# A change to a kernel

A Trainium2 kernel in Tile. Each change is traced through the code before it is run; then its result is given, and at the end why.

## The inputs

From the reference program:

~~~python
D_MODEL = 1024
BATCH = 1
SEQ = 1024
DEPTH = 2
GRID_W = 64
CTX_LEN = 256
HEAD_DIM = 64
GLA_HEADS = 4
NA_HEADS = 6
SWA_HEADS = 6
SWA_KV_HEADS = 2
GLA_W = GLA_HEADS * HEAD_DIM
NA_W = NA_HEADS * HEAD_DIM
SWA_W = SWA_HEADS * HEAD_DIM
SWA_KV_W = SWA_KV_HEADS * HEAD_DIM
MIX_WIDTH = GLA_W + NA_W + SWA_W
GLA_RANK = 16
GLA_TAU = 16.0
GLA_CHUNK = 64
NA_KH = 8
NA_KW = 16
NA_QW = 16
NA_CB = NA_KW + NA_QW
SWA_WINDOW = 128
SWA_BLOCK = 128
ROPE_THETA = 10000.0
NORM_EPS = 1e-6
D_FF = -(-8 * D_MODEL // (3 * 256)) * 256
IN_SPLITS = (GLA_W, GLA_W, GLA_W, GLA_W, GLA_RANK, GLA_RANK, NA_W, NA_W, NA_W, SWA_W, SWA_KV_W, SWA_KV_W)
IN_WIDTH = sum(IN_SPLITS)
kernel_name = 'hybrid_parallel_head_groups_dit'
_drawn_inputs = setup_inputs
def setup_inputs(seed: int = 0) -> dict:
    key = jax.random.key(seed)
    ks = jax.random.split(key, 24)
    f32 = jnp.float32
    D = D_MODEL
    def nrm(k, shape, s):
        return jax.random.normal(k, shape, f32) * s
    return {
        'x': nrm(ks[0], (BATCH, SEQ, D), 1.0),
        'c': nrm(ks[1], (BATCH, D), 1.0),
        'ctx': nrm(ks[2], (BATCH, CTX_LEN, D), 1.0),
        'c_ctx': nrm(ks[3], (D,), 1.0),
        'w_mod': nrm(ks[4], (DEPTH, D, 6 * D), 0.5 * D ** -0.5),
        'b_mod': nrm(ks[5], (DEPTH, 6 * D), 0.02),
        'norm_mix': 1.0 + nrm(ks[6], (DEPTH, D), 0.05),
        'norm_ffn': 1.0 + nrm(ks[7], (DEPTH, D), 0.05),
        'w_in': nrm(ks[8], (DEPTH, D, IN_WIDTH), D ** -0.5),
        'gla_wa2_f': nrm(ks[9], (DEPTH, GLA_RANK, GLA_W), GLA_RANK ** -0.5),
        'gla_ba_f': nrm(ks[10], (DEPTH, GLA_W), 0.5),
        'gla_wa2_b': nrm(ks[11], (DEPTH, GLA_RANK, GLA_W), GLA_RANK ** -0.5),
        'gla_ba_b': nrm(ks[12], (DEPTH, GLA_W), 0.5),
        'gla_norm': 1.0 + nrm(ks[13], (DEPTH, GLA_W), 0.05),
        'na_rpb': nrm(ks[14], (DEPTH, NA_HEADS, 2 * NA_KH - 1, 2 * NA_KW - 1), 0.1),
        'swa_sink': nrm(ks[15], (DEPTH, SWA_HEADS), 0.5),
        'w_out': nrm(ks[16], (DEPTH, MIX_WIDTH, D), MIX_WIDTH ** -0.5),
        'w_gate': nrm(ks[17], (DEPTH, D, D_FF), D ** -0.5),
        'w_up': nrm(ks[18], (DEPTH, D, D_FF), D ** -0.5),
        'w_down': nrm(ks[19], (DEPTH, D_FF, D), D_FF ** -0.5),
        'final_norm': 1.0 + nrm(ks[20], (D,), 0.05),
    }
def setup_inputs(seed=0):
    import zlib
    import numpy as np
    out = dict(_drawn_inputs(seed))
    spreads = {}
    factors = {'norm_mix': 3.772,
     'gla_wa2_f': 3.36,
     'gla_wa2_b': 3.295,
     'gla_norm': 7.884,
     'na_rpb': 8.0,
     'swa_sink': 8.0,
     'norm_ffn': 6.167}
    for name, (base, spread) in spreads.items():
        noise = np.random.default_rng([zlib.crc32(name.encode()), seed]).standard_normal(out[name].shape)
        drawn = base * np.exp(spread * noise) if base else spread * noise
        out[name] = jnp.asarray(drawn.astype(out[name].dtype))
    for name, factor in factors.items():
        out[name] = (out[name] * factor).astype(out[name].dtype)
    return out
~~~

## The kernel

This version passes the check below. Parts that the changes do not touch are left out, as marked.

~~~python
import math
from contextlib import ExitStack
import numpy as np
import concourse.bass as bass
import concourse.tile as tile
from concourse import mybir
from concourse.masks import make_identity
from concourse._compat import with_exitstack
F32 = mybir.dt.float32
F32R = mybir.dt.float32r
I32 = mybir.dt.int32
AF = mybir.ActivationFunctionType
ALU = mybir.AluOpType
AX = mybir.AxisListType
PSUM = bass.MemoryType.PSUM
DRAM = bass.MemoryType.DRAM
D = 1024
KD = 8
T = 1024
C = 256
N = T + C
DEPTH = 2
FF = 2816
NF = FF // 128
EPS = 1e-6
BIG = 1e30
B0, B1, BC = (0, 512), (512, 512), (1024, 256)
KR = (4, 16)
RP_H, RP_W = 23, 63
def host_constants():
# ... lines 31 to 52 left out
    s64, c64 = np.arange(64)[:, None], np.arange(64)[None, :]
    tri = np.zeros((2, 128, 128), f)
    for d in range(2):
        m = (s64 <= c64) if d == 0 else (s64 >= c64)
        for b in range(2):
            tri[d, 64 * b:64 * b + 64, 64 * b:64 * b + 64] = m
    bones = np.zeros((128, 2), f)
    bones[:64, 0] = 1.0 / 64
    bones[64:, 1] = 1.0 / 64
    sel = np.zeros((128, 4), f)
    for j in range(4):
        sel[32 * j, j] = 1.0
    zsel = np.zeros((112, 2), f)
    for b in (0, 56):
        zsel[b:b + 32, 0] = 1.0
# ... lines 68 to 70 left out
    return {
        "rope": np.ascontiguousarray(rope, f),
        "swam": swam,
        "nam": nam.reshape(2, 128, 1152),
        "tri": tri,
        "bones": bones,
        "zsel": zsel,
        "sel": sel,
    }
@with_exitstack
def hybrid_layers(ctx: ExitStack, tc: tile.TileContext, A, K, out):
    nc = tc.nc
    V, S, G, PE, SY = nc.vector, nc.scalar, nc.gpsimd, nc.tensor, nc.sync
    cst = ctx.enter_context(tc.tile_pool(name="cst", bufs=1))
    big = ctx.enter_context(tc.tile_pool(name="big", bufs=1))
    wp = ctx.enter_context(tc.tile_pool(name="wp", bufs=1))
    wk = ctx.enter_context(tc.tile_pool(name="wk", bufs=1))
    sm = ctx.enter_context(tc.tile_pool(name="sm", bufs=8))
    ps = ctx.enter_context(tc.tile_pool(name="ps", bufs=1, space=PSUM))
    dr = ctx.enter_context(tc.tile_pool(name="dr", bufs=1, space=DRAM))
    uid = [0]
    def nm(s):
        uid[0] += 1
        return f"{s}_{uid[0]}"
    def t_h(s, dt=F32R):
        return big.tile([128, N], dt, tag="h", name=nm(s), bufs=16)
    def t_s(s, dt=F32):
        return big.tile([128, N], dt, tag="s5", name=nm(s), bufs=9)
    def t_w2(s, shape=(128, 512), dt=F32):
        return wk.tile(list(shape), dt, tag="w2", name=nm(s), bufs=6)
    def t_ev(s):
        return wk.tile([128, 512], F32, tag="ev", name=nm(s), bufs=2)
    def t_p(s):
        return wk.tile([128, 640], F32, tag="p5", name=nm(s), bufs=4)
    def p_a(s):
        return ps.tile([128, 512], F32, tag="pa", name=nm(s), bufs=2)
    def p_b(s):
        return ps.tile([128, 512], F32, tag="pb", name=nm(s), bufs=3)
    def p_c(s):
        return ps.tile([128, 512], F32, tag="pc", name=nm(s), bufs=3)
    turn = [0]
    def either(f, g, s):
        turn[0] ^= 1
        return (f if turn[0] else g)(s)
    def small(s, w=1):
        return sm.tile([128, w], F32, tag=f"s{w}", name=nm(s), bufs=7)
    ident = cst.tile([128, 128], F32, name="ident")
    make_identity(nc, ident)
    ones = cst.tile([128, 128], F32, name="ones")
    G.memset(ones, 1.0)
    epsb = cst.tile([128, 1], F32, name="epsb")
    G.memset(epsb, EPS)
    rows = t_w2("rows", (128, 128))
    bmrows = t_w2("bmrows", (128, 128))
    G.memset(rows, 0.0)
# ... lines 126 to 134 left out
    pv = cst.tile([128, 64], F32, name="pv")
    bmT = cst.tile([128, 96], F32, name="bmT")
# ... lines 137 to 139 left out
    sT = cst.tile([128, KD, 32], F32, name="sT")
    G.memset(sT, 0.0)
    S.activation(sT[:, :, 0:2].rearrange("p k v -> p v k"), pp[:, 0:16].rearrange("p (v k) -> p v k", k=8), AF.Silu)
    V.tensor_copy(pv, pp[:, 0:64])
    V.tensor_copy(bmT, pp[:, 128:224])
    swam = cst.tile([128, 384], F32, name="swam")
    bones = cst.tile([128, 2], F32, name="bones")
    tri = cst.tile([128, 2, 128], F32, name="tri")
    zsel = cst.tile([112, 2], F32, name="zsel")
    sel = cst.tile([128, 4], F32, name="sel")
    SY.dma_start(sel, K["sel"])
    def load_constants():
        SY.dma_start(swam, K["swam"])
        SY.dma_start(bones, K["bones"])
        SY.dma_start(tri, K["tri"].rearrange("d p c -> p d c"))
        SY.dma_start(zsel, K["zsel"])
    modT = [cst.tile([128, 2, 48], F32, name=f"modT{l}") for l in range(DEPTH)]
    av = [cst.tile([128, 2, 2, 8], F32, name=f"av{l}") for l in range(DEPTH)]
    zs = [cst.tile([128, 112], F32, name=f"zs{i}") for i in range(2)]
# ... lines 159 to 162 left out
    fq = cst.tile([128, 40], F32, name="fq")
    wz = [None] * DEPTH
    nsink = [cst.tile([128, 6], F32, name=f"nsink{l}") for l in range(DEPTH)]
    qsc = cst.tile([128, 1], F32, name="qsc")
    G.memset(qsc[0:64], -0.125)
    G.memset(qsc[64:128], 1.0)
    xD = [dr.tile([128, KD, N], F32, name=f"xD{l}") for l in range(DEPTH)]
    yD = [[dr.tile([D, n], F32, name=f"yD{l}_{o}") for (o, n) in (B0, B1, BC)] for l in range(DEPTH)]
    vswD = [dr.tile([N, 128], F32, name=f"vswD{l}") for l in range(DEPTH)]
    vcD = [dr.tile([C, 384], F32, name=f"vcD{l}") for l in range(DEPTH)]
    vD = [dr.tile([T, 384], F32, name=f"vD{l}") for l in range(DEPTH)]
    naD = [[dr.tile([128, N], F32, name=f"naD{l}_{i}") for i in range(6)] for l in range(DEPTH)]
    swD = [[dr.tile([128, N], F32, name=f"swD{l}_{i}") for i in range(4)] for l in range(DEPTH)]
    sgD = [[dr.tile([128, N], F32, name=f"sgD{l}_{i}") for i in range(2)] for l in range(DEPTH)]
    laD = [[dr.tile([128, N], F32, name=f"laD{l}_{i}") for i in range(4)] for l in range(DEPTH)]
    rpD = [dr.tile([6, RP_H, RP_W], F32, name=f"rpD{l}") for l in range(DEPTH)]
    def t_raw(name, shape, dt=F32):
        return wp.tile(shape, dt, tag="wr", name=nm(name), bufs=2)
    def run(gen):
        for _ in gen:
            pass
    def merge(a, b, na, nb, drain=True):
        live = [True, True]
        while live[0] or (drain and live[1]):
            for i, (g, n) in enumerate(((a, na), (b, nb))):
                for _ in range(n):
                    if live[i]:
                        try:
                            r = next(g)
                        except StopIteration:
                            live[i] = False
                            break
                        yield r
    def seq(*gens):
        for g in gens:
            yield from g
    def split(raw, name, shape):
        h = wp.tile(shape, F32R, tag="wh", name=nm(name + "h"), bufs=4)
        S.activation(h, raw, AF.Copy)
        l = wp.tile(shape, F32R, tag="wl", name=nm(name + "l"), bufs=4)
        V.tensor_tensor(l, raw, h.bitcast(F32), ALU.subtract)
        return h, l
    def wcols(w, c0):
        r = t_raw("wr", [128, KD, 128])
        SY.dma_start(r, w[:, c0:c0 + 128].rearrange("(k p) f -> p k f", p=128))
        return split(r, "wc", [128, KD, 128])
    def wtok(w, pieces):
        width = sum(n for _, n in pieces)
        res = []
        for q in range(4):
            r = t_raw("wt", [128, 2, width])
            o = 0
            for c0, n in pieces:
                SY.dma_start(r[:, :, o:o + n],
                             w[256 * q:256 * q + 256, c0:c0 + n].rearrange("(k p) f -> p k f", p=128))
                o += n
            res.append(split(r, "wt", [128, 2, width]))
        return res
    def mod_vectors(l, w):
        for v in range(2):
            V.scalar_tensor_tensor(av[l][:, w, v], modT[l][:, v, 24 * w + 8:24 * w + 16], 1.0,
                                   pv[:, 16 + 16 * w + 8 * l:24 + 16 * w + 8 * l], ALU.add, ALU.mult)
    def modulation_first(l):
        acc = p_a("mod")
        for k in range(KD):
            ws = []
            for hf in range(2):
                r = t_h("wm", F32)
                (SY if hf else S).dma_start(r[:, 0:1024], A["w_mod"][l, k * 128:(k + 1) * 128,
                                                                     hf * 1024:hf * 1024 + 1024])
                ws.append(r)
            for j in range(4):
                PE.matmul(acc[32 * j:32 * j + 32, :], sT[:, k, :], ws[j // 2][:, (j % 2) * 512:(j % 2) * 512 + 512],
                          start=(k == 0), stop=(k == KD - 1), tile_position=(0, 32 * j))
        ev = t_w2("mev")
        V.tensor_copy(ev, acc)
        tp = p_a("modt")
        for i in range(4):
            PE.transpose(tp[:, i * 128:(i + 1) * 128], ev[:, i * 128:(i + 1) * 128], ident)
        for v in range(2):
            V.tensor_tensor(
                modT[l][:, v, 0:16].rearrange("p (j i) -> p j i", i=4),
                tp.rearrange("p (i j r) -> p j i r", i=4, r=32)[:, :, :, v],
                bmT[:, 48 * l:48 * l + 16].rearrange("p (j i) -> p j i", i=4),
                ALU.add)
        mod_vectors(l, 0)
    def modulation(l, u0, u1, alloc, bank):
        for u in range(u0, u1):
            mac = wk.tile([128, 128], F32, tag="mac", name=nm("mac"), bufs=1)
            for q in range(4):
                r = alloc()
                rv = r.rearrange("p (k f) -> p k f", k=2)
                SY.dma_start(rv, A["w_mod"][l, 256 * q:256 * q + 256, 512 * u:512 * u + 512]
                             .rearrange("(k p) f -> p k f", p=128))
                acc = bank("mod")
                for k in range(2):
                    for j in range(4):
                        PE.matmul(acc[32 * j:32 * j + 32, 0:128], sT[:, 2 * q + k, :], rv[:, k, 128 * j:128 * j + 128],
                                  start=(k == 0), stop=(k == 1), tile_position=(0, 32 * j))
                if q == 0:
                    V.tensor_copy(mac, acc[:, 0:128])
                else:
                    V.tensor_tensor(mac, mac, acc[:, 0:128], ALU.add)
                yield
            tp = bank("modt")
            PE.transpose(tp[:, 0:128], mac, ident)
            for v in range(2):
                V.tensor_tensor(modT[l][:, v, 4 * u:4 * u + 4],
                                tp[:, 0:128].rearrange("p (j r) -> p j r", r=32)[:, :, v],
                                bmT[:, 48 * l + 4 * u:48 * l + 4 * u + 4], ALU.add)
            if u == 3 or u == 9:
                mod_vectors(l, u // 6)
            yield
    def sumsq(x, o, n):
        ss = t_w2("ss")
        S.activation(ss[:, :n], x[0][:, o:o + n], AF.Square)
        for k in range(1, KD):
            sq = t_w2("sq")
            S.activation(sq[:, :n], x[k][:, o:o + n], AF.Square)
            V.tensor_tensor(ss[:, :n], ss[:, :n], sq[:, :n], ALU.add)
        return ss
    def rstd_block(x, o, n):
        ss = sumsq(x, o, n)
        m = n // 4
        pb = p_b("ssb")
        for j in range(n // 128):
            PE.matmul(pb[32 * j:32 * j + 32, 0:128], ones[:, 0:32], ss[:, 128 * j:128 * j + 128], start=True, stop=True,
                      tile_position=(0, 32 * j))
        rq = t_w2("rq", (128, 128))
        S.activation(rq[:m], pb[:m, 0:128], AF.Sqrt, bias=epsb[:m], scale=1.0 / D)
        V.reciprocal(rq[:m], rq[:m])
        pr = p_b("rsb")
        nt = n // 128
        rs = t_w2("rs")
        V.tensor_tensor(rs[:m, :n].rearrange("p (j t) -> p j t", t=128),
                        rq[:m].unsqueeze(1).to_broadcast([m, nt, 128]),
                        sel[:m, :nt].unsqueeze(2).to_broadcast([m, nt, 128]), ALU.mult)
        PE.matmul(pr[:, :n], ones[:m, :], rs[:m, :n], start=True, stop=True)
        rs = t_w2("rs")
        S.activation(rs[:, :n], pr[:, :n], AF.Copy)
        return rs
    def norm_block(l, which, x, hh, hl, blk):
        o, n = blk
        v = 1 if o == 1024 else 0
        rs = rstd_block(x, o, n)
        for k in range(KD):
            t = t_w2("nt")
            (G if k % 2 else V).tensor_tensor(t[:, :n], x[k][:, o:o + n], rs[:, :n], ALU.mult)
            a = av[l][:, which, v, k:k + 1]
            b = modT[l][:, v, 24 * which + k:24 * which + k + 1]
            V.tensor_scalar(t[:, :n], t[:, :n], a, b, ALU.mult, ALU.add)
            S.activation(hh[k][:, o:o + n], t[:, :n], AF.Copy)
            V.tensor_tensor(hl[k][:, o:o + n], t[:, :n], hh[k][:, o:o + n].bitcast(F32), ALU.subtract)
            yield
    def proj_T(w, hh, hl, blk, pt):
        o, n = blk
        wh, wl = w
        for k in range(KD):
            for i, (a, b) in enumerate(((wh, hh), (wh, hl), (wl, hh))):
                PE.matmul(pt[:, :n], a[:, k, :], b[k][:, o:o + n],
                          start=(k == 0 and i == 0), stop=(k == KD - 1 and i == 2))
    def proj_tok(ws, hh, hl, t, pt, c0, n):
        for k in range(KD):
            wh, wl = ws[k // 2]
            for i, (a, b) in enumerate(((hh, wh), (hh, wl), (hl, wh))):
                PE.matmul(pt[:, :n], a[k][:, t * 128:(t + 1) * 128], b[:, k % 2, c0:c0 + n],
                          start=(k == 0 and i == 0), stop=(k == KD - 1 and i == 2))
    blkidx = {0: 0, 512: 1, 1024: 2}
    def rev(t, off, dims):
        return bass.AP(tensor=t.tensor, offset=t.offset + off, ap=[list(t.ap[0])] + dims)
    def prep(l):
        raw = t_raw("wzr", [112, 4, 128])
        G.memset(raw, 0.0)
        for d, (w2, b2) in enumerate((("gla_wa2_f", "gla_ba_f"), ("gla_wa2_b", "gla_ba_b"))):
            b = 56 * d
            rv = raw.rearrange("r (p d) c -> r d p c", d=2)
            for r in range(3):
                SY.dma_start(rv[b + 16 * r:b + 16 * r + 16, d], A[w2][l].rearrange("r (p c) -> r p c", c=128))
            for r in range(2):
                SY.dma_start(rv[b + 48 + r:b + 49 + r, d],
                             A[b2][l].rearrange("(o p c) -> o p c", o=1, c=128))
        rf = raw.rearrange("r a b -> r (a b)")
        wz[l] = cst.tile([112, 4, 128], F32R, tag="wz", name=nm("wz"))
        hi = t_w2("wzh", (112, 512), F32R)
        V.tensor_copy(hi, rf)
        lo = t_w2("wzl", (112, 512))
        V.tensor_tensor(lo, rf, hi.bitcast(F32), ALU.subtract)
        V.tensor_scalar(lo, lo, zsel[:, 1:2], None, ALU.mult)
        V.scalar_tensor_tensor(wz[l].rearrange("r a b -> r (a b)"), hi.bitcast(F32), zsel[:, 0:1], lo,
                               ALU.mult, ALU.add)
        SY.dma_start(nsink[l], A["swa_sink"][l:l + 1, :].broadcast_to([128, 6]))
        V.tensor_scalar(nsink[l], nsink[l], -1.0, None, ALU.mult)
        z = t_w2("rz", (6, RP_H * 21))
        G.memset(z, 0.0)
        zv = rpD[l].rearrange("h a b -> h (a b)").rearrange("h (t f) -> h t f", t=3)
        for i in range(3):
            SY.dma_start(zv[:, i], z)
        rb = t_w2("rb", (6, 465))
        SY.dma_start(rb, A["na_rpb"][l].rearrange("h a b -> h (a b)"))
        rv = t_w2("rv", (6, 465))
        V.tensor_scalar(rv, rev(rb, 464, [[-1, 465]]), -1.0, None, ALU.mult)
        SY.dma_start(rpD[l][:, 4:19, 16:47], rv.rearrange("h (a b) -> h a b", b=31))
    def gla(l, hh, hl, ctx_out):
# ... lines 366 to 368 left out
        blks = (BC, B0, B1)
        def vtile(t):
            return vt[t // 5][:, (t % 5) * 256:(t % 5) * 256 + 256]
        def gproj(items, put, with_ctx=True):
            w = [wcols(w_in, c0) for c0, _ in items]
            for blk in blks:
                for i, (c0, ctx_too) in enumerate(items):
                    if blk is BC and not (ctx_too or with_ctx):
                        continue
                    pt = either(p_a, p_c, "gp")
                    proj_T(w[i], hh, hl, blk, pt)
                    put(i, blk, pt)
                    yield
        kT, qT = [t_s("gk"), t_s("gk")], [t_s("gq"), t_s("gq")]
        dsts = [kT[0], qT[0], kT[1], qT[1]]
        def put_qk(i, blk, pt):
            o, n = blk
            S.activation(dsts[i][:, o:o + n], pt[:, :n], AF.Copy)
        def put_g(i, blk, pt):
            o, n = blk
            ev = t_ev("gg")
            S.activation(ev[:, :n], pt[:, :n], AF.Silu)
            SY.dma_start(sgD[l][i][:, o:o + n], ev[:, :n])
# ... lines 392 to 429 left out
        def chain():
            state = [[None, None], [None, None]]
            for d, blk, visit in ((0, BC, 0), (1, BC, 1), (0, B0, 0), (1, B1, 0), (0, B1, 1), (1, B0, 1)):
                for p in range(2):
                    state[p][d] = yield from gla_block(l, p, d, blk, visit, qT[p], kT[p], oT[p], vtile,
                                                       state[p][d], ctx_out or blk is not BC)
        def finish():
            fb = blks if ctx_out else blks[1:]
            pb = p_b("gms")
            for p in range(2):
                for o, n in fb:
                    sq = t_w2("osq")
                    S.activation(sq[:, :n], oT[p][:, o:o + n], AF.Square)
                    for j in range(n // 128):
                        c = 2 * (10 * p + o // 128 + j)
                        PE.matmul(pb[:, c:c + 2], sq[:, 128 * j:128 * j + 128], bones, start=True, stop=True)
            if not ctx_out:
                V.memset(pb[:, 16:20], 1.0)
            S.activation(fq[:, 0:36 + 4 * ctx_out], pb[:, 0:36 + 4 * ctx_out], AF.Sqrt, bias=epsb)
            V.reciprocal(fq[:, 0:36 + 4 * ctx_out], fq[:, 0:36 + 4 * ctx_out])
            for p in range(2):
                gn = pv[:, 56 + 2 * l + p:57 + 2 * l + p]
                for o, n in fb:
                    nt, c = n // 128, 2 * (10 * p + o // 128)
                    sg = t_w2("sg")
                    SY.dma_start(sg[:, :n], sgD[l][p][:, o:o + n])
                    bc = t_w2("bc")
                    V.tensor_copy(bc[:, :n].rearrange("p (j c) -> p j c", c=64),
                                  fq[:, c:c + 2 * nt].unsqueeze(2).to_broadcast([128, 2 * nt, 64]))
                    tp = p_c("fqt")
# ... lines 460 to 467 left out
    def gla_block(l, p, d, blk, visit, qT, kT, oT, vtile, st_in, full):
        o, n = blk
        nt, nch = n // 128, n // 64
# ... lines 471 to 493 left out
        tp = p_b("ket")
# ... lines 495 to 499 left out
        def csv(c):
            return cs[c % 2][:, (c // 2) * 64:(c // 2) * 64 + 64]
# ... lines 502 to 510 left out
        sx = wk.tile([128, 7, 64], F32, tag="sx", name=nm("sx"), bufs=2)
        st_out = wk.tile([128, 64], F32, tag="gst", name=nm("gst"), bufs=6)
# ... lines 513 to 562 left out
    def swa_proj(l, hh, hl, ctx_out):
        w_in = A["w_in"][l]
        for g in range(2):
            ws = wtok(w_in, ((2208 + 192 * g, 192), (2592 + 64 * g, 64), (2720 + 64 * g, 64)))
            for o, n in (BC, B0, B1):
                sts = []
                for j in range(n // 128):
# ... lines 570 to 579 left out
                    if o < 1024:
                        m4 = tm[:, 0:256].rearrange("p (h a c) -> p h a c", a=2, c=32)
                        rt = wk.tile([128, 96], F32, tag="rt", name=nm("rt"), bufs=2)
# ... lines 583 to 596 left out
                for i in range(2):
# ... lines 598 to 605 left out
                    SY.dma_start(swD[l][2 * g + i][:, o:o + n], ev[:, :n])
    def nv_proj(l, hh, hl):
        w_in = A["w_in"][l]
        ws = wtok(w_in, ((1824, 384),))
        for t in range(10):
            pt = p_a("nvp")
            proj_tok(ws, hh, hl, t, pt, 0, 384)
            ev = t_ev("nvev")
            S.activation(ev[:, :384], pt[:, :384], AF.Copy)
            dst = vD[l][t * 128:(t + 1) * 128, :] if t < 8 else vcD[l][(t - 8) * 128:(t - 7) * 128, :]
            SY.dma_start(dst, ev[:, :384])
            yield
    def nqk_proj(l, hh, hl, ctx_out):
        w_in = A["w_in"][l]
        for p in range(3):
            for qk in range(2):
                w = wcols(w_in, 1056 + 384 * qk + 128 * p)
                for blk in (BC, B0, B1):
# ... lines 624 to 635 left out
                    yield
    def load_dup(src, r0, nn):
        r = t_s("raw")
        for i in range(2):
            SY.dma_start(r[64 * i:64 * i + 64, 0:nn], src[r0:r0 + 64, 0:nn])
        return r
    def make_q(src, r0, nn, alloc):
        r = load_dup(src, r0, nn)
        q = alloc("q", F32R)
        S.activation(q[:, 0:nn], r[:, 0:nn], AF.Copy)
        G.tensor_tensor(q[64:128, 0:nn], r[64:128, 0:nn], q[64:128, 0:nn].bitcast(F32), ALU.subtract)
        return q
    def make_k(src, r0, alloc):
        r = load_dup(src, r0, N)
        k1, k2 = alloc("k1", F32R), alloc("k2", F32R)
        S.activation(k1, r, AF.Copy)
        G.tensor_tensor(k2[0:64], r[0:64], k1[0:64].bitcast(F32), ALU.subtract)
        return k1, k2
    def qk(dst, q, k, qs, ks):
        PE.matmul(dst, qs(q), ks(k[0]), start=True, stop=False)
        PE.matmul(dst, qs(q)[0:64], ks(k[1])[0:64], start=False, stop=True)
    def softmax_pair(nl, emit_loc, emit_ctx, bias, nsk, rr):
        m = small("m", 2)
        sc = p_c("sc")
        pr = [t_p("P") if nsk is not None else wp.tile([128, 640], F32, tag=w, name=nm("P"), bufs=4)
# ... lines 661 to 672 left out
        for i in range(2):
            P = pr[i][:, 0:nl + 256]
# ... lines 675 to 682 left out
    flip = [0]
    def evac(dst, src):
        flip[0] ^= 1
        if flip[0]:
            V.tensor_copy(dst, src)
        else:
            S.activation(dst, src, AF.Copy)
    def pv_pair(pr, nck, vfun, op, bank):
        c = 0
        while c < nck:
# ... lines 693 to 708 left out
            c += w
    def normalised(op, rr, nt, grid=False):
        bc = t_w2("bc")
        n = 128 * nt
# ... lines 713 to 718 left out
        dst, num, den = ys[:, :n], op[:, :n], rt[:, :n]
# ... lines 720 to 725 left out
    def pipeline(tiles):
        before = None
        for scores, values in tiles:
            scores()
            if before:
                before()
            before = values
            yield
        before()
    def swa_mix(l, ctx_out):
        nn = N if ctx_out else T
        vsw = t_s("vsw")
        SY.dma_start(vsw.rearrange("p (t e) -> p t e", e=128), vswD[l].rearrange("(t p) e -> p t e", p=128))
        ks = [make_k(swD[l][2 * g + 1], 64, t_s) for g in range(2)]
        def tile(pair, qs, nsk, b, i, jt, nt, box):
            lo, hi = (max(i - 1, 0), min(i + 2, 8)) if i < 8 else (0, 0)
            m0 = 128 * (lo - i + 1) if i < 8 else 0
            cks = list(range(lo, hi)) + [8, 9]
            nl = 128 * (hi - lo)
            def qsl(x):
                return x[:, i * 128:(i + 1) * 128]
            def scores():
                if jt == 0:
                    box["rr"] = small("rr", 8)
                box[jt] = softmax_pair(
                    nl,
                    lambda a, dst: qk(dst, qs[a], ks[pair[a][0]], qsl, lambda x: x[:, lo * 128:hi * 128]),
                    lambda a, dst: qk(dst, qs[a], ks[pair[a][0]], qsl, lambda x: x[:, T:N]),
                    lambda a: swam[:, m0:m0 + nl], nsk, box["rr"][:, 2 * jt:2 * jt + 2])
            def vf(a, c):
                o = cks[c] * 128 + 64 * pair[a][0]
                return vsw[:, o:o + 64]
            def values():
                if jt == 0:
                    box["op"] = p_b("swo")
                op = box["op"]
                pv_pair(box[jt], len(cks), vf, op[:, 128 * jt:128 * jt + 128], p_b)
                if jt == nt - 1:
                    ys = normalised(op, box["rr"], nt)
                    for a in range(2):
                        r0 = 640 + 64 * (3 * pair[a][0] + pair[a][1])
                        SY.dma_start(yD[l][b][r0:r0 + 64, :], ys[64 * a:64 * a + 64, :128 * nt])
            return scores, values
        def tiles():
            for pair in (((0, 0), (0, 1)), ((1, 0), (1, 1)), ((0, 2), (1, 2))):
                qs = [make_q(swD[l][2 * g + j // 2], 64 * (j % 2), nn, t_s) for g, j in pair]
                h0, h1 = [3 * g + j for g, j in pair]
                nsk = rev(nsink[l], h0, [[h1 - h0, 2]])
                for b, grp in enumerate(((0, 1, 2, 3), (4, 5, 6, 7), (8, 9))[:3 if ctx_out else 2]):
                    box = {}
                    for jt, i in enumerate(grp):
                        yield tile(pair, qs, nsk, b, i, jt, len(grp), box)
        return pipeline(tiles())
    CS = (0, 8, 24, 32)
    PAT = (0, 1, 1, 2)
    PCOL = (16, 8, 0)
    def na_mix(l, ctx_out):
        nn = N if ctx_out else T
        vctx = t_s("vctx")
        SY.dma_start(vctx[:, 0:768].rearrange("p (t e) -> p t e", e=384), vcD[l].rearrange("(t p) e -> p t e", p=128))
        def tile(p, qs, ks, half, n, nt, gms, vw, box):
            ctx_tile = half == 2
            def qsl(x):
                o = T + 128 * n if ctx_tile else (4 * half + n) * 128
                return x[:, o:o + 128]
            def ksl(x):
                return x[:, 0:T].rearrange("p (r c) -> p r c", c=64)[:, 4 * half:4 * half + 12, CS[n]:CS[n] + 32]
            def scores():
                if n == 0:
                    box["rr"] = small("rr", 8)
                box[n] = softmax_pair(
                    0 if ctx_tile else 384,
                    lambda j, dst: qk(dst, qs[j], ks[j], qsl, ksl),
                    lambda j, dst: qk(dst, qs[j], ks[j], qsl, lambda x: x[:, T:N]),
                    lambda j: gms[j][:, PAT[n] * 384:(PAT[n] + 1) * 384],
                    None, box["rr"][:, 2 * n:2 * n + 2])
            def vf(a, c):
                if c < 3 and not ctx_tile:
                    o = ((n % 2) * 4 + half + c) * 128 + 64 * a
                    return vw[n // 2][:, o:o + 64]
                o = (c if ctx_tile else c - 3) * 384 + 128 * p + 64 * a
                return vctx[:, o:o + 64]
            def values():
                if n == 0:
                    box["op"] = p_b("nao")
                op = box["op"]
                pv_pair(box[n], 2 if ctx_tile else 5, vf, op[:, n * 128:(n + 1) * 128],
                        p_a)
                if n == nt - 1:
                    ys = normalised(op, box["rr"], nt, not ctx_tile)
                    SY.dma_start(yD[l][half][256 + 128 * p:384 + 128 * p, :], ys[:, :128 * nt])
            return scores, values
        def tiles():
            for p in range(3):
# ... lines 820 to 841 left out
                for half in range(2):
# ... lines 843 to 853 left out
                    for n in range(4):
                        yield tile(p, qs, ks, half, n, 4, gms, vw, box)
        return pipeline(tiles())
    def out_proj(l, blks):
        yh, yl = [t_h("yh") for _ in range(KD)], [t_h("yl") for _ in range(KD)]
        x = [t_s("x") for _ in range(KD)]
        nn = N if len(blks) == 3 else T
        for k in range(KD):
            SY.dma_start(x[k][:, :nn], xD[l][:, k, :nn])
        def part(grp):
            for o, n in grp:
                for k in range(KD):
                    r = t_w2("yr")
                    SY.dma_start(r[:, :n], yD[l][blkidx[o]][128 * k:128 * k + 128, :])
                    S.activation(yh[k][:, o:o + n], r[:, :n], AF.Copy)
                    V.tensor_tensor(yl[k][:, o:o + n], r[:, :n], yh[k][:, o:o + n].bitcast(F32), ALU.subtract)
            for m in range(KD):
                w = wcols(A["w_out"][l], 128 * m)
                for o, n in grp:
                    pt = either(p_a, p_c, "op")
                    proj_T(w, yh, yl, (o, n), pt)
                    v = 1 if o == 1024 else 0
                    V.scalar_tensor_tensor(x[m][:, o:o + n], pt[:, :n], modT[l][:, v, 16 + m:17 + m],
                                           x[m][:, o:o + n], ALU.mult, ALU.add)
                yield
        run(part(blks[:-1]))
        def norms():
            for blk in blks[:-1]:
                yield from norm_block(l, 1, x, yh, yl, blk)
        run(merge(part(blks[-1:]), norms(), 1, 2))
        run(norm_block(l, 1, x, yh, yl, blks[-1]))
        return x, yh, yl
    def ffn(l, x, hh, hl, blks):
        for f in range(NF):
            wg = wcols(A["w_gate"][l], 128 * f)
            wu = wcols(A["w_up"][l], 128 * f)
            r = t_raw("wd", [128, D])
            SY.dma_start(r, A["w_down"][l, 128 * f:128 * f + 128, :])
            wd = split(r, "wd", [128, D])
            for o, n in blks:
                pg = p_a("pg")
                proj_T(wg, hh, hl, (o, n), pg)
                pu = p_a("pu")
                proj_T(wu, hh, hl, (o, n), pu)
                a = t_w2("a")
                S.activation(a[:, :n], pg[:, :n], AF.Silu)
                V.tensor_tensor(a[:, :n], a[:, :n], pu[:, :n], ALU.mult)
                ah, al = t_w2("ah", dt=F32R), t_w2("al", dt=F32R)
                S.activation(ah[:, :n], a[:, :n], AF.Copy)
                V.tensor_tensor(al[:, :n], a[:, :n], ah[:, :n].bitcast(F32), ALU.subtract)
                v = 1 if o == 1024 else 0
                for m in range(KD):
                    pd = either(p_b, p_c, "pd")
                    for i, (w, b) in enumerate(((wd[0], ah), (wd[0], al), (wd[1], ah))):
                        PE.matmul(pd[:, :n], w[:, m * 128:(m + 1) * 128], b[:, :n], start=(i == 0), stop=(i == 2))
                    V.scalar_tensor_tensor(x[m][:, o:o + n], pd[:, :n], modT[l][:, v, 40 + m:41 + m],
                                           x[m][:, o:o + n], ALU.mult, ALU.add)
                yield (f, (o, n))
    x = [t_s("x") for _ in range(KD)]
    for o, n in (BC, B0, B1):
        raws = []
        for j in range(n // 128):
            r = wp.tile([128, D], F32, tag="wh" if j % 2 == 0 else "wl", name=nm("xr"), bufs=4)
            t0 = o + j * 128
            src = A["x"][0, t0:t0 + 128, :] if o < T else A["ctx"][0, t0 - T:t0 - T + 128, :]
            (S if j % 2 else SY).dma_start(r, src)
            raws.append(r)
        for k in range(KD):
            tp = either(p_b, p_c, "xt")
            for j in range(n // 128):
                PE.transpose(tp[:, j * 128:(j + 1) * 128], raws[j][:, k * 128:(k + 1) * 128], ident)
            evac(x[k][:, o:o + n], tp[:, :n])
    modulation_first(0)
    load_constants()
    for l in range(DEPTH):
        ctx_out = l < DEPTH - 1
        blks = (BC, B0, B1) if ctx_out else (B0, B1)
        if l == 0:
            hh, hl = [t_h("hh") for _ in range(KD)], [t_h("hl") for _ in range(KD)]
            for blk in (BC, B0, B1):
                run(norm_block(l, 0, x, hh, hl, blk))
        nn = N if ctx_out else T
        for k in range(KD):
            SY.dma_start(xD[l][:, k, :nn], x[k][:, :nn])
        prep(l)
        chain, finish = gla(l, hh, hl, ctx_out)
        rest = modulation(l, 4, 12, lambda: t_raw("wm", [128, 1024]), p_a) if l == 0 else iter(())
        proj = seq(swa_proj(l, hh, hl, ctx_out), nv_proj(l, hh, hl), nqk_proj(l, hh, hl, ctx_out))
        proj = merge(proj, rest, 2, 1)
        run(merge(chain(), proj, 1, 1, False))
        run(merge(seq(finish(), swa_mix(l, ctx_out)), proj, 1, 1))
        run(na_mix(l, ctx_out))
        x, hh, hl = out_proj(l, blks)
        ahead = modulation(l + 1, 0, 12, lambda: t_s("wm")[:, 0:1024], p_c) if ctx_out else iter(())
        for step in merge(ffn(l, x, hh, hl, blks), ahead, 1, 1):
            if ctx_out and step is not None and step[0] == NF - 1:
                run(norm_block(l + 1, 0, x, hh, hl, step[1]))
    for o, n in (B0, B1):
        ss = sumsq(x, o, n)
        outs = [wp.tile([128, D], F32, tag="wh", name=nm("fo"), bufs=4) for _ in range(4)]
        for k in range(KD):
            t = t_w2("fx")
            S.activation(t, x[k][:, o:o + n], AF.Copy, scale=pv[:, 48 + k:49 + k])
            tp = either(p_b, p_c, "ft")
            for j in range(4):
                PE.transpose(tp[:, j * 128:(j + 1) * 128], t[:, j * 128:(j + 1) * 128], ident)
            for j in range(4):
                evac(outs[j][:, k * 128:(k + 1) * 128], tp[:, j * 128:(j + 1) * 128])
        pb = p_a("fss")
        for j in range(4):
            PE.matmul(pb[:, j:j + 1], ss[:, 128 * j:128 * j + 128], ones[:, 0:1], start=True, stop=True)
        fr = small("fr", 8)
        S.activation(fr[:, 0:4], pb[:, 0:4], AF.Sqrt, bias=epsb, scale=1.0 / D)
        V.reciprocal(fr[:, 0:4], fr[:, 0:4])
        for j in range(4):
            V.tensor_scalar(outs[j], outs[j], fr[:, j:j + 1], None, ALU.mult)
            SY.dma_start(out[0, o + 128 * j:o + 128 * j + 128, :], outs[j])
_INS = ['x', 'c', 'ctx', 'c_ctx', 'w_mod', 'b_mod', 'norm_mix', 'norm_ffn', 'w_in', 'gla_wa2_f', 'gla_ba_f',
        'gla_wa2_b', 'gla_ba_b', 'gla_norm', 'na_rpb', 'swa_sink', 'w_out', 'w_gate', 'w_up', 'w_down', 'final_norm']
_OUTS = [((1, 1024, 1024), 'float32')]
def kernel(**inputs):
# ... lines 975 to 981 left out
    for name in _INS:
        a = _np.ascontiguousarray(inputs[name])
        arrays[f"in_{name}_dram"] = a
        ins[name] = nc.dram_tensor(f"in_{name}_dram", a.shape, _mybir.dt.from_np(a.dtype), kind="ExternalInput").ap()
    for name, a in host_constants().items():
        arrays[f"in_const_{name}_dram"] = a
        consts[name] = nc.dram_tensor(f"in_const_{name}_dram", a.shape, _mybir.dt.from_np(a.dtype),
                                      kind="ExternalInput").ap()
    outs = []
    for i, (shape, dtype) in enumerate(_OUTS):
        dt = _mybir.dt.from_np(_np.dtype(dtype))
        outs.append(nc.dram_tensor(f"out_{i}_dram", shape, dt, kind="ExternalOutput").ap())
# ... lines 994 to 999 left out
~~~

## The check

Each version is built for the chip and then run in the instruction-level simulator with its race detector on. The run must end, and the outputs must be finite and agree with the reference within bounds. A version can fail by a data race, a semaphore race, a deadlock, NaN or inf, wrong values, a read of memory that it has not written, or a refusal by the build. The simulator fills memory that was never written with NaN and refuses most reads of bytes that still belong to an earlier tile. Tile gives a tile its slot at its first write; tiles of one tag take their slots in the order in which the code first writes them, while other ready work may be reordered; a deadlock over slots is found when the kernel is built. The race detector takes semaphore waits and drains, with what follows from them, as order. Queue order serves between TensorE's matmuls and transposes, except in the row-tile case below; on another engine it does not order a compute instruction's write after an earlier compute instruction's read, whatever the distance. It also counts as data races, when nothing orders them, two engines on one PSUM bank and 32-partition quadrant, reads included; two matmuls from different row tiles of one tiling mode into one bank and quadrant; and two Pool instructions in which different Q7 cores both read or both write the same 16 partitions, the cores being counted from each operand's start partition. A wait on an engine's compute instruction covers its earlier compute instructions. Most reads of SBUF or PSUM bytes last written under another tensor's name are refused, padding included.

## Change 1, to the kernel above

~~~diff
--- before.py
+++ after.py
@@ -59,9 +59,6 @@
     bones = np.zeros((128, 2), f)
     bones[:64, 0] = 1.0 / 64
     bones[64:, 1] = 1.0 / 64
-    sel = np.zeros((128, 4), f)
-    for j in range(4):
-        sel[32 * j, j] = 1.0
     zsel = np.zeros((112, 2), f)
     for b in (0, 56):
         zsel[b:b + 32, 0] = 1.0
@@ -75,7 +72,6 @@
         "tri": tri,
         "bones": bones,
         "zsel": zsel,
-        "sel": sel,
     }
 @with_exitstack
 def hybrid_layers(ctx: ExitStack, tc: tile.TileContext, A, K, out):
@@ -118,8 +114,8 @@
     make_identity(nc, ident)
     ones = cst.tile([128, 128], F32, name="ones")
     G.memset(ones, 1.0)
-    epsb = cst.tile([128, 1], F32, name="epsb")
-    G.memset(epsb, EPS)
+    mhalf = cst.tile([128, 40], F32, name="mhalf")
+    G.memset(mhalf, -0.5)
     rows = t_w2("rows", (128, 128))
     bmrows = t_w2("bmrows", (128, 128))
     G.memset(rows, 0.0)
@@ -146,8 +142,6 @@
     bones = cst.tile([128, 2], F32, name="bones")
     tri = cst.tile([128, 2, 128], F32, name="tri")
     zsel = cst.tile([112, 2], F32, name="zsel")
-    sel = cst.tile([128, 4], F32, name="sel")
-    SY.dma_start(sel, K["sel"])
     def load_constants():
         SY.dma_start(swam, K["swam"])
         SY.dma_start(bones, K["bones"])
@@ -273,46 +267,54 @@
             if u == 3 or u == 9:
                 mod_vectors(l, u // 6)
             yield
-    def sumsq(x, o, n):
-        ss = t_w2("ss")
-        S.activation(ss[:, :n], x[0][:, o:o + n], AF.Square)
-        for k in range(1, KD):
+    def square_sums(x, blks):
+        ss = {o: t_p("ss") for o, _ in blks}
+        def add(k, blk):
+            o, n = blk
+            if k == 0:
+                S.activation(ss[o][:, :n], x[0][:, o:o + n], AF.Square)
+                return
             sq = t_w2("sq")
             S.activation(sq[:, :n], x[k][:, o:o + n], AF.Square)
-            V.tensor_tensor(ss[:, :n], ss[:, :n], sq[:, :n], ALU.add)
-        return ss
-    def rstd_block(x, o, n):
-        ss = sumsq(x, o, n)
-        m = n // 4
+            V.tensor_tensor(ss[o][:, :n], ss[o][:, :n], sq[:, :n], ALU.add)
+        return ss, add
+    def inverse_root(dst, src, scale, n):
+        V.tensor_scalar(dst, src, scale, EPS, ALU.mult, ALU.add)
+        G.tensor_tensor(dst, dst, mhalf[:, :n], ALU.pow)
+    def token_rstd(ss, n):
         pb = p_b("ssb")
         for j in range(n // 128):
-            PE.matmul(pb[32 * j:32 * j + 32, 0:128], ones[:, 0:32], ss[:, 128 * j:128 * j + 128], start=True, stop=True,
-                      tile_position=(0, 32 * j))
-        rq = t_w2("rq", (128, 128))
-        S.activation(rq[:m], pb[:m, 0:128], AF.Sqrt, bias=epsb[:m], scale=1.0 / D)
-        V.reciprocal(rq[:m], rq[:m])
+            PE.matmul(pb[:, j:j + 1], ss[:, 128 * j:128 * j + 128], ones[:, 0:1], start=True, stop=True)
+        rq = small("rq", 8)
+        inverse_root(rq[:, :n // 128], pb[:, :n // 128], 1.0 / D, n // 128)
+        return rq
+    def across(rq, n):
+        bc = t_w2("rbc")
+        V.tensor_copy(bc[:, :n].rearrange("p (j t) -> p j t", t=128),
+                      rq[:, :n // 128].unsqueeze(2).to_broadcast([128, n // 128, 128]))
         pr = p_b("rsb")
-        nt = n // 128
-        rs = t_w2("rs")
-        V.tensor_tensor(rs[:m, :n].rearrange("p (j t) -> p j t", t=128),
-                        rq[:m].unsqueeze(1).to_broadcast([m, nt, 128]),
-                        sel[:m, :nt].unsqueeze(2).to_broadcast([m, nt, 128]), ALU.mult)
-        PE.matmul(pr[:, :n], ones[:m, :], rs[:m, :n], start=True, stop=True)
+        for j in range(n // 128):
+            PE.transpose(pr[:, 128 * j:128 * j + 128], bc[:, 128 * j:128 * j + 128], ident)
         rs = t_w2("rs")
         S.activation(rs[:, :n], pr[:, :n], AF.Copy)
         return rs
-    def norm_block(l, which, x, hh, hl, blk):
+    def modulate(l, which, t, k, hh, hl, blk):
         o, n = blk
         v = 1 if o == 1024 else 0
-        rs = rstd_block(x, o, n)
+        a = av[l][:, which, v, k:k + 1]
+        b = modT[l][:, v, 24 * which + k:24 * which + k + 1]
+        S.activation(hh[k][:, o:o + n], t, AF.Identity, bias=b, scale=a)
+        u = t_w2("u")
+        V.tensor_scalar(u[:, :n], t, a, b, ALU.mult, ALU.add)
+        V.tensor_tensor(hl[k][:, o:o + n], u[:, :n], hh[k][:, o:o + n].bitcast(F32), ALU.subtract)
+    def norm_block(l, which, x, ss, hh, hl, blk):
+        o, n = blk
+        with tc.high_priority(0):
+            rs = across(token_rstd(ss[o], n), n)
         for k in range(KD):
             t = t_w2("nt")
             (G if k % 2 else V).tensor_tensor(t[:, :n], x[k][:, o:o + n], rs[:, :n], ALU.mult)
-            a = av[l][:, which, v, k:k + 1]
-            b = modT[l][:, v, 24 * which + k:24 * which + k + 1]
-            V.tensor_scalar(t[:, :n], t[:, :n], a, b, ALU.mult, ALU.add)
-            S.activation(hh[k][:, o:o + n], t[:, :n], AF.Copy)
-            V.tensor_tensor(hl[k][:, o:o + n], t[:, :n], hh[k][:, o:o + n].bitcast(F32), ALU.subtract)
+            modulate(l, which, t[:, :n], k, hh, hl, blk)
             yield
     def proj_T(w, hh, hl, blk, pt):
         o, n = blk
@@ -443,10 +445,9 @@
                     for j in range(n // 128):
                         c = 2 * (10 * p + o // 128 + j)
                         PE.matmul(pb[:, c:c + 2], sq[:, 128 * j:128 * j + 128], bones, start=True, stop=True)
-            if not ctx_out:
-                V.memset(pb[:, 16:20], 1.0)
-            S.activation(fq[:, 0:36 + 4 * ctx_out], pb[:, 0:36 + 4 * ctx_out], AF.Sqrt, bias=epsb)
-            V.reciprocal(fq[:, 0:36 + 4 * ctx_out], fq[:, 0:36 + 4 * ctx_out])
+            for p in range(2):
+                c0, c1 = 20 * p, 20 * p + (20 if ctx_out else 16)
+                inverse_root(fq[:, c0:c1], pb[:, c0:c1], 1.0, c1 - c0)
             for p in range(2):
                 gn = pv[:, 56 + 2 * l + p:57 + 2 * l + p]
                 for o, n in fb:
@@ -860,6 +861,7 @@
         nn = N if len(blks) == 3 else T
         for k in range(KD):
             SY.dma_start(x[k][:, :nn], xD[l][:, k, :nn])
+        ss, add = square_sums(x, blks)
         def part(grp):
             for o, n in grp:
                 for k in range(KD):
@@ -875,15 +877,17 @@
                     v = 1 if o == 1024 else 0
                     V.scalar_tensor_tensor(x[m][:, o:o + n], pt[:, :n], modT[l][:, v, 16 + m:17 + m],
                                            x[m][:, o:o + n], ALU.mult, ALU.add)
+                    add(m, (o, n))
                 yield
         run(part(blks[:-1]))
         def norms():
             for blk in blks[:-1]:
-                yield from norm_block(l, 1, x, yh, yl, blk)
+                yield from norm_block(l, 1, x, ss, yh, yl, blk)
         run(merge(part(blks[-1:]), norms(), 1, 2))
-        run(norm_block(l, 1, x, yh, yl, blks[-1]))
+        run(norm_block(l, 1, x, ss, yh, yl, blks[-1]))
         return x, yh, yl
     def ffn(l, x, hh, hl, blks):
+        ss, add = square_sums(x, blks)
         for f in range(NF):
             wg = wcols(A["w_gate"][l], 128 * f)
             wu = wcols(A["w_up"][l], 128 * f)
@@ -908,21 +912,52 @@
                         PE.matmul(pd[:, :n], w[:, m * 128:(m + 1) * 128], b[:, :n], start=(i == 0), stop=(i == 2))
                     V.scalar_tensor_tensor(x[m][:, o:o + n], pd[:, :n], modT[l][:, v, 40 + m:41 + m],
                                            x[m][:, o:o + n], ALU.mult, ALU.add)
-                yield (f, (o, n))
+                    if f == NF - 1:
+                        add(m, (o, n))
+                yield (f, (o, n), ss)
+    def final_block(x, ss, blk):
+        o, n = blk
+        fr = token_rstd(ss[o], n)
+        outs = [wp.tile([128, D], F32, tag=w, name=nm("fo"), bufs=b)
+                for w, b in (("wr", 2), ("wr", 2), ("wh", 4), ("wl", 4))]
+        for k in range(KD):
+            t = t_w2("fx")
+            S.activation(t, x[k][:, o:o + n], AF.Copy, scale=pv[:, 48 + k:49 + k])
+            tp = either(p_b, p_c, "ft")
+            for j in range(4):
+                PE.transpose(tp[:, j * 128:(j + 1) * 128], t[:, j * 128:(j + 1) * 128], ident)
+            for j in range(4):
+                if j % 2:
+                    S.activation(outs[j][:, k * 128:(k + 1) * 128], tp[:, j * 128:(j + 1) * 128], AF.Copy,
+                                 scale=fr[:, j:j + 1])
+                else:
+                    V.tensor_scalar(outs[j][:, k * 128:(k + 1) * 128], tp[:, j * 128:(j + 1) * 128], fr[:, j:j + 1],
+                                    None, ALU.mult)
+        for j in range(4):
+            SY.dma_start(out[0, o + 128 * j:o + 128 * j + 128, :], outs[j])
     x = [t_s("x") for _ in range(KD)]
     for o, n in (BC, B0, B1):
         raws = []
-        for j in range(n // 128):
+        nt = n // 128
+        sq = small("xsq", 8)
+        for j in range(nt):
             r = wp.tile([128, D], F32, tag="wh" if j % 2 == 0 else "wl", name=nm("xr"), bufs=4)
             t0 = o + j * 128
             src = A["x"][0, t0:t0 + 128, :] if o < T else A["ctx"][0, t0 - T:t0 - T + 128, :]
             (S if j % 2 else SY).dma_start(r, src)
+            junk = t_raw("junk", [128, D])
+            S.activation(junk, r, AF.Square, accum_out=sq[:, j:j + 1])
             raws.append(r)
+        inverse_root(sq[:, :nt], sq[:, :nt], 1.0 / D, nt)
+        rs = across(sq, n)
         for k in range(KD):
-            tp = either(p_b, p_c, "xt")
-            for j in range(n // 128):
+            tp = either(p_a, p_c, "xt")
+            for j in range(nt):
                 PE.transpose(tp[:, j * 128:(j + 1) * 128], raws[j][:, k * 128:(k + 1) * 128], ident)
-            evac(x[k][:, o:o + n], tp[:, :n])
+            e = t_p("xe")
+            S.activation(e[:, :n], tp[:, :n], AF.Copy)
+            V.tensor_tensor(x[k][:, o:o + n], e[:, :n], rs[:, :n], ALU.mult)
+            SY.dma_start(xD[0][:, k, o:o + n], e[:, :n])
     modulation_first(0)
     load_constants()
     for l in range(DEPTH):
@@ -931,10 +966,12 @@
         if l == 0:
             hh, hl = [t_h("hh") for _ in range(KD)], [t_h("hl") for _ in range(KD)]
             for blk in (BC, B0, B1):
-                run(norm_block(l, 0, x, hh, hl, blk))
-        nn = N if ctx_out else T
-        for k in range(KD):
-            SY.dma_start(xD[l][:, k, :nn], x[k][:, :nn])
+                o, n = blk
+                for k in range(KD):
+                    modulate(0, 0, x[k][:, o:o + n], k, hh, hl, blk)
+        else:
+            for k in range(KD):
+                SY.dma_start(xD[l][:, k, :T], x[k][:, :T])
         prep(l)
         chain, finish = gla(l, hh, hl, ctx_out)
         rest = modulation(l, 4, 12, lambda: t_raw("wm", [128, 1024]), p_a) if l == 0 else iter(())
@@ -946,28 +983,11 @@
         x, hh, hl = out_proj(l, blks)
         ahead = modulation(l + 1, 0, 12, lambda: t_s("wm")[:, 0:1024], p_c) if ctx_out else iter(())
         for step in merge(ffn(l, x, hh, hl, blks), ahead, 1, 1):
-            if ctx_out and step is not None and step[0] == NF - 1:
-                run(norm_block(l + 1, 0, x, hh, hl, step[1]))
-    for o, n in (B0, B1):
-        ss = sumsq(x, o, n)
-        outs = [wp.tile([128, D], F32, tag="wh", name=nm("fo"), bufs=4) for _ in range(4)]
-        for k in range(KD):
-            t = t_w2("fx")
-            S.activation(t, x[k][:, o:o + n], AF.Copy, scale=pv[:, 48 + k:49 + k])
-            tp = either(p_b, p_c, "ft")
-            for j in range(4):
-                PE.transpose(tp[:, j * 128:(j + 1) * 128], t[:, j * 128:(j + 1) * 128], ident)
-            for j in range(4):
-                evac(outs[j][:, k * 128:(k + 1) * 128], tp[:, j * 128:(j + 1) * 128])
-        pb = p_a("fss")
-        for j in range(4):
-            PE.matmul(pb[:, j:j + 1], ss[:, 128 * j:128 * j + 128], ones[:, 0:1], start=True, stop=True)
-        fr = small("fr", 8)
-        S.activation(fr[:, 0:4], pb[:, 0:4], AF.Sqrt, bias=epsb, scale=1.0 / D)
-        V.reciprocal(fr[:, 0:4], fr[:, 0:4])
-        for j in range(4):
-            V.tensor_scalar(outs[j], outs[j], fr[:, j:j + 1], None, ALU.mult)
-            SY.dma_start(out[0, o + 128 * j:o + 128 * j + 128, :], outs[j])
+            if step is not None and step[0] == NF - 1:
+                if ctx_out:
+                    run(norm_block(l + 1, 0, x, step[2], hh, hl, step[1]))
+                else:
+                    final_block(x, step[2], step[1])
 _INS = ['x', 'c', 'ctx', 'c_ctx', 'w_mod', 'b_mod', 'norm_mix', 'norm_ffn', 'w_in', 'gla_wa2_f', 'gla_ba_f',
         'gla_wa2_b', 'gla_ba_b', 'gla_norm', 'na_rpb', 'swa_sink', 'w_out', 'w_gate', 'w_up', 'w_down', 'final_norm']
 _OUTS = [((1, 1024, 1024), 'float32')]
~~~

### Trace

1. Hunks in order.
- `host_constants`: `sel` is removed from the body and the dict.
- `epsb` [128,1] is replaced by `mhalf` [128,40], set to -0.5.
- The `sel` tile and its DMA are removed.
- `sumsq` and `rstd_block` are replaced. `square_sums` uses tags p5 and w2. `inverse_root` is a V op then a G `pow`. `token_rstd` uses pb and s8. `across` uses w2 and pb. `modulate` uses w2. `norm_block` takes `ss`.
- `finish`: the memset, Sqrt and reciprocal become `inverse_root` per p on `fq` and `pb`.
- `out_proj`: `ss` tiles, and `add` after each x update.
- `ffn`: `add` at f = 21. New `final_block` uses tags wr, wh, wl, w2, pb, pc.
- Prologue: `junk` (wr), `sq` (s8), `e` (p5), banks pa/pc, and stores to `xD[0]`.
- Layer loop: `modulate` for l = 0, and the `xD[1]` store of `:T`.
- The tail loop is replaced by `final_block` inside the ffn merge.

2. Removed names. All printed uses of `epsb` and `sel` go with the diff. The omitted parts (finish, gla, gla_block, host_constants, kernel, na_mix, normalised, nqk_proj, pv_pair, softmax_pair, swa_proj, tiles) are not traced.

3. Is `inverse_root` legal? `V.tensor_scalar` has one tensor input, PSUM or SBUF, and immediates. `G.tensor_tensor(dst, dst, mhalf[:, :n], ALU.pow)` touches only SBUF: `rq`, `fq`, `sq`, `mhalf`. All operands start at partition 0 over 128 partitions, so core k keeps to partitions 16k..16k+15. The widest n is 20, within 40. On `pow` for GpSimd the Trainium skill does not say; this stays an open risk of refusal.

4. `finish` columns. The writes go to c = 2(10p + o//128 + j).
- With `ctx_out`: p = 0 covers 0..19 and p = 1 covers 20..39, and the reads are 0:20 and 20:40.
- Without: 0..15 and 20..35 are written, and the reads are 0:16 and 20:36. Columns 16..19 are no longer read, so the memset is unneeded.
- The later reads `fq[:, c:c + 2 * nt]` for B0 and B1 are 0:8, 8:16, 20:28, 28:36, all written.

5. Values of the norm. `pb[:, j:j+1] = ss_jᵀ · ones[:, 0:1]` puts token 128j+t on partition t, column j. Each matmul has `start=True, stop=True`, so nothing accumulates and earlier columns keep their data. `bc[p, j, t] = rq[p, j]`, and after the transpose `pr[t, 128j+p] = rq[p, j]`, the rstd of token 128j+p on every partition. That matches the feature-major `x[k]`.

6. Prologue. `r` holds tokens on partitions, and `accum_out=sq[:, j:j + 1]` gives the sum over D. Only `:nt` is read (2, 4, 4). `x[k]` takes the normalised value while `xD[0]` takes the raw `e`. The three blocks cover 1024..1279, 0..511 and 512..1023, all N columns that `out_proj(0)` reloads. `junk` is write-only on wr (bufs 2). `raws` holds 2 wh and 2 wl of 4 each. `tp` is read by ScalarE alone.

7. `modulate`. `hh` = round(a·t+b) on ScalarE, and `hl` = u − hh with u from VectorE, so hh + hl ≈ u even if the two engines round differently. For l = 0, `av[0][:, 0]` and `modT[0][:, v, 0:8]` are written by `modulation_first(0)` earlier. For l = 1, `nn` was already T, so the store of `:T` is unchanged.

8. Slots in `out_proj`. Three `ss` tiles of p5 (bufs 4) are live, and each is released after its `token_rstd`. `add(0, ·)` comes first for each block since m starts at 0. In `norm_block` w2 holds `rs` across the k loop plus `nt` and `u`, with `yr` or `sq` interleaved and short-lived; six slots suffice.

9. `ffn` for l = 0. `ahead` has 12 × 5 = 60 yields, merged 1:1, and f = 21 begins at step 64. So `av[1]` and `modT[1]` are complete before `norm_block(1, 0, …)`. The p5 tiles of `out_proj` are all released by then.

10. `final_block` slots at f = 21, l = 1, `blks = (B0, B1)`. Live wh tiles are wg-h, wu-h and wd-h, 3 of 4; wl is the same. They stay live until B1's matmuls. The B0 call comes between B0 and B1 in code order.
- `outs[2]` takes the fourth wh slot and `outs[3]` the fourth wl slot. These were held by f = 20's wd tiles, whose readers precede.
- `outs[0]` and `outs[1]` take both wr slots; the raws `wu` and `wd` were consumed by `split`.
- B1's ffn work allocates no wr, wh or wl.
- The B1 call needs two wr slots, freed by B0's output DMAs, which depend only on B0's evacuations.
No cycle forms. Each out tile is 4096 B per partition, equal to [128, 8, 128] fp32.

11. Do two engines read one bank in `final_block`? `tp` is one [128,512] tile, a single bank. j = 0, 2 read it on VectorE and j = 1, 3 on ScalarE, at disjoint columns over all four quadrants. The Trainium skill, "PSUM — Partial Sum Buffer", states that two engines on one bank and quadrant collide, reads against reads included, even at disjoint columns. Tile's tracker serialises any same-bank pair of two engines within one tensor, and all four reads are of the tile from `tp = either(p_b, p_c, "ft")`. The pairs therefore get waits.

12. Coverage in `final_block`. Each `outs[j]` is written for k = 0..7, all 1024 columns, before its DMA. After the transpose tokens lie on partitions, so `fr[:, j:j + 1]` scales token 128j+p correctly. `fr` columns 0..3 are written by `inverse_root`. `ss[0]` is complete, because `add` ran for m = 0..7 before the yield. Rows 0..1023 of `out` are all stored.

13. Space. `mhalf` needs 160 B per partition, against the 4 B of `epsb` and 16 B of `sel`. No tag grows: `junk` [128,1024] equals the wr maximum, and `e` and `ss` use the 640-column p5 shape. The growth is small and the total cannot be formed from the printed lines.

14. Neighbours. In-place `G.tensor_tensor` on `rq` follows a VectorE write and precedes a VectorE read; both are tile dependencies. In `finish` the two Pool ops touch disjoint columns of `fq` and both read `mhalf`, each core on its own partitions. The s8 tag (bufs 7) holds at most a few short-lived tiles.

15. Weighing. No fault follows from the printed lines. The open risks, in order, are a refusal of `ALU.pow` on GpSimd or of `tc.high_priority(0)`, space near the limit, and the accuracy of `pow`. The riskiest new access is the mixed ScalarE and VectorE read of `tp` in `final_block`, closed by both engines reading the one tile from `tp = either(p_b, p_c, "ft")`. The forecast is a pass.

Verdict before the run: it passes the check (chance of passing: 66 in 100).

### Result

The version passed the check.

## Why change 1 passed

A near version deadlocked:

~~~text
DeadlockException: Deadlock detected!
Tile ft_5404_29387 (needed by I-29388, InstMatmult from kernel.py::927) is waiting for a slot of tag 'pb' of pool 'ps' (bufs=3); all of that tag's slots are held by ft_5392_29321, ft_5396_29343, ft_5400_29365.
Tile ft_5406_29398 (needed by I-29399, InstMatmult from kernel.py::927) is waiting for a slot of tag 'pc' of pool 'ps' (bufs=3); all of that tag's slots are held by ft_5394_29332, ft_5398_29354, ft_5402_29376.
Tile fo_5390_29318 (needed by I-29329, InstActivation from kernel.py::930) is waiting for a slot of tag 'wh' of pool 'wp' (bufs=4); all of that tag's slots are held by fo_5387_29315, fo_5388_29316, fo_5389_29317, wdh_5363_29184.
[cut]
~~~

From that version to this one:

~~~diff
--- before.py
+++ after.py
@@ -919,5 +919,6 @@
         o, n = blk
         fr = token_rstd(ss[o], n)
-        outs = [wp.tile([128, D], F32, tag="wh", name=nm("fo"), bufs=4) for _ in range(4)]
+        outs = [wp.tile([128, D], F32, tag=w, name=nm("fo"), bufs=b)
+                for w, b in (("wr", 2), ("wr", 2), ("wh", 4), ("wl", 4))]
         for k in range(KD):
             t = t_w2("fx")
~~~

The easiest place to break was slot allocation in `final_block`. It now runs inside the last `f` trip of `ffn`, and its call for B0 stands between B0 and B1. At that point `split` has three live tiles on tag "wh" (for `wg`, `wu`, `wd`) and three on "wl", each with `bufs=4`, and B1's matmuls still read them.

The line `for w, b in (("wr", 2), ("wr", 2), ("wh", 4), ("wl", 4))` asks for only the one spare "wh" slot, the one spare "wl" slot and two "wr" slots whose raws `split` has consumed.

The near version put all four `outs` on "wh". Its message shows fo_5390_29318 waiting, with the tag held by fo_5387_29315, fo_5388_29316, fo_5389_29317 and wdh_5363_29184. The "wh" tiles of `wg` and `wu` are not among the holders: their last readers, B1's `pg` and `pu` matmuls on tag "pa", could be scheduled ahead, so three `outs` found slots and `wdh` alone blocked the fourth. The fourth evacuation could not run, so no `ft` tile was released, and all three "pb" and all three "pc" slots filled. After `split`, only `pd` matmuls read `wd[0]`, so by the code the remaining readers of `wdh` are B1's `pd` matmuls, which draw on `either(p_b, p_c, "pd")` and so get no bank. The message is cut before naming them.

The rule comes from the code and the message: a slot is freed only after the last access of its holder. The kernel before the change also took four "wh" tiles, but after the layer loop, when no weight tile had readers left. The deadlock was found at build, so no program existed.

The trace in hindsight. Step 10 decided it: three of four "wh" and "wl" slots stay live for B1, and `outs` takes one of each plus two "wr", which is the line the near version lacks. The count in step 10 is cautious: in the message only `wd`'s "wh" tile still holds its slot.

Step 2 and the space total in step 13 rested on left-out lines. Step 11 rested on the builder serialising same-bank reads of one tile; the race detector raised nothing there.

The result settles that the build accepts `ALU.pow` on GpSimd and `tc.high_priority(0)`, that space suffices, and that `pow` meets the bounds in the simulator. Accuracy of `pow` on a chip: not run.

To carry over. When an epilogue moves inside a loop whose weight tiles still have later readers, count the live tiles of each tag at that point against `bufs`. The epilogue's tiles that must all be live together are safe when they fit in the slots left over, and they must not need the slot of a tile whose later readers wait behind the epilogue.
